# A change to a kernel

A Trainium2 kernel in raw Bass. Each change is traced through the code before it is run; then its result is given, and at the end why.

## The inputs

From the reference program:

~~~python
D_MODEL = 1024
BATCH = 1
SEQ = 256
DEPTH = 2
CTX_LEN = 256
GRID_W = 64
EPS = 1e-6
ROPE_BASE = 10000.0
Q_BLOCK = 128
MLA_HEADS = 8
MLA_Q_RANK = 384
MLA_KV_RANK = 256
MLA_NOPE = 64
MLA_ROPE = 32
MLA_V = 64
MLA_SCALE = (MLA_NOPE + MLA_ROPE) ** -0.5
GLA_HEADS = 4
GLA_DK = 64
GLA_DV = 128
GLA_GATE_RANK = 16
GLA_GATE_TAU = 16.0
GLA_CHUNK = 64
GLA_QK_W = GLA_HEADS * GLA_DK
GLA_V_W = GLA_HEADS * GLA_DV
NA_HEADS = 8
NA_HEAD_DIM = 64
NA_KH = 8
NA_KW = 16
NA_W = NA_HEADS * NA_HEAD_DIM
NA_SCALE = NA_HEAD_DIM ** -0.5
FFN_HIDDEN = ((8 * D_MODEL + 3 * 256 - 1) // (3 * 256)) * 256
N_BRANCH = 3
MLA_OUT_W = MLA_HEADS * MLA_V
A_SPLITS = (MLA_Q_RANK, MLA_KV_RANK, MLA_ROPE)
B_SPLITS = (GLA_QK_W, GLA_QK_W, GLA_V_W, GLA_V_W, GLA_GATE_RANK, GLA_GATE_RANK)
C_SPLITS = (NA_W, NA_W, NA_W)
GROUP_SPLITS = (sum(A_SPLITS), sum(B_SPLITS), sum(C_SPLITS), N_BRANCH * D_MODEL)
IN_WIDTH = sum(GROUP_SPLITS)
_first_inputs = first_inputs
HEAD_DIM = 64
WINDOW = 128
def setup_inputs(seed=0):
    out = dict(first_inputs(seed))
    for name, value in second_inputs(seed + 1).items():
        if name != "x":
            out[name + "_2"] = value
    return out
def setup_inputs(seed=0):
    import zlib
    import numpy as np
    out = dict(_drawn_inputs(seed))
    spreads = {}
    factors = {'diff_subln_g_2': 8.0, 'swa_sink_2': 8.0}
    for name, (base, spread) in spreads.items():
        noise = np.random.default_rng([zlib.crc32(name.encode()), seed]).standard_normal(out[name].shape)
        drawn = base * np.exp(spread * noise) if base else spread * noise
        out[name] = __import__('jax').numpy.asarray(drawn.astype(out[name].dtype))
    for name, factor in factors.items():
        out[name] = (out[name] * factor).astype(out[name].dtype)
    return out
~~~

## The kernel

This version passes the check below. Parts that the changes do not touch are left out, as marked.

~~~python
import math
from contextlib import ExitStack, contextmanager
import numpy as np
import concourse.bass as bass
from concourse import mybir
F32, F32R, BF16, I32 = mybir.dt.float32, mybir.dt.float32r, mybir.dt.bfloat16, mybir.dt.int32
ALU, ACT, AX = mybir.AluOpType, mybir.ActivationFunctionType, mybir.AxisListType
P = 128
D, KD = 1024, 8
S, T = 256, 512
L = 2
QR, KVR, NOPE, ROPE, HD = 384, 256, 64, 32, 64
# ... lines 13 to 90 left out
    def at(self, label, turn=None):
        if self.known is None:
            return self.sem, 1
        base, per, n = self.known[label]
        if turn is None:
            return self.sem, base + per * (n - 1)
        return self.sem, turn * per + base if per else base
def program(nc, a, out, known):
    signals = {}
    with ExitStack() as stack:
# ... lines 101 to 118 left out
        dve_done, pool_done = signal("dve_done"), signal("pool_done")
# ... lines 120 to 134 left out
        def at(offset, name, shape, dt=F32):
            n = int(np.prod(shape[1:])) * (2 if dt == BF16 else 4)
            t = nc.alloc_sbuf_tensor_at(name, shape, dt, offset=offset)
            return t, offset + ((n + 31) // 32) * 32
# ... lines 139 to 147 left out
        narrow = (at(x_place + 192, "xh_n", [P, KD, T], F32R)[0], at(x_place + KD * T * 4 + 192, "xl_n", [P, KD, T], F32R)[0])
        place[0] += 192
        par = sb("par", [P, 2 * P + 48])
        mod = sb("mod", [P, 2 * L, 48])
        cpad = sb("cpad", [P, 8, 32])
        mul = sb("mul", [P, 2, 8])
        ones = sb("ones", [P, P])
        eps = sb("eps", [P, 4])
        zero = sb("zero", [P, 32], BF16)
        ones_b = ones[:].bitcast(BF16)[:, 0:P]
        zeros = zero[:].unsqueeze(1).broadcast_to([P, 16, 32])
        bands = nc.dram_tensor("bias_bands", (L, 7, HEADS, GRID_W, GRID_W), F32, kind="Internal").ap()
        cst = sb("cst", [P, N_CONST1])
        gln = sb("gln", [P, L, P])
        wg = sb("wg", [P, 512])
        stat = sb("stat", [P, T])
        sq = sb("sq", [P, 2, T])
        y = sb("y", [P, 12, T])
        scratch = place[0]
        y_at = scratch - 12 * T * 4
# ... lines 168 to 174 stand in the diff
            return cst[0:rows, o:o + n]
        def col(name, k):
            return par[:, PAR[name][0] + k:PAR[name][0] + k + 1]
        psum = stack.enter_context(nc.psum_tensor("psum", [P, 8, 512], F32))
        bank = [psum[:, b, :] for b in range(8)]
        ident = const("ident")
        o = scratch
        xtok, o = at(o, "xtok", [P, 4, D])
        ptok, o = at(o, "ptok", [P, 3, P])
        o = scratch
        vtok, o = at(o, "vtok", [P, 4, 512])
        qdh, o = at(o, "qdh", [P, 3, T], F32R)
        qdl, o = at(o, "qdl", [P, 3, T], F32R)
        kvh, o = at(o, "kvh", [P, 2, T], F32R)
        kvl, o = at(o, "kvl", [P, 2, T], F32R)
        kr, _ = at(y_at + 11 * T * 4, "kr", [P, T])
        o_att = o
        qt, o = at(o, "qt", [P, 2, T])
        kt, o = at(o, "kt", [P, 2, T])
        pr, o = at(o, "pr", [P, 2, T])
# ... lines 195 to 206 left out
        ktok, _ = at(y_at + 8 * T * 4, "ktok", [P, 4, S])
# ... lines 208 to 354 left out
        def mods(n):
            segments.append((0, len(mod_at), [(2048, mod_panel(MOD_ORDER[len(mod_at) + i])) for i in range(n)]))
            for _ in range(n):
                raws.append(("m", len(mod_at)))
                mod_at.append(len(raws) - 1)
# ... lines 360 to 378 left out
                line(*body(4, 0))
            line(ffn_out_panel(w_out, 10, 0))
            return first
        base = {}
        for l in range(L):
            w = a["w_in"][l]
            up = (full(a["mla_w_q_up"][l], 3, 0, 384), full(a["mla_w_kv_up"][l], 2, 0, D), full(a["mla_w_q_up"][l], 3, 384, 384))
            if l == 0:
                base["mla", l] = len(sizes)
                for j in range(4):
                    mods(2)
                    line((2 * N_DOWN, lambda it, w=w, j=j: [((N_DOWN * i, 1, N_DOWN), rows(w, 2 * j + i, 1)[:, :, 0:N_DOWN]) for i in range(2)]))
                line(*up)
            else:
                base["mla", l] = line(full(w, 8, C_KV, 256), full(w, 8, C_KR - 64, QH), full(w, 8, 256, P), full(w, 8, 0, 256), *up)
            if l == 0:
                mods(9)
            base["gla", l] = line(full(w, 8, C_GQ, 256))
            if l == 0:
                mods(14)
# ... lines 399 to 404 stand in the diff
            base["na", l] = line(qk[0], v[0], qk[1], qk[2], v[1])
            if l == 0:
# ... lines 407 to 413 stand in the diff
                base["ffn", l, part] = ffn_panels(a["w_ffn_in"][l], a["w_ffn_out"][l])
        for l in range(L):
            base["ffn1", l] = ffn_panels(a["ffn1_w_in_2"][l], a["ffn1_w_out_2"][l])
            base["win2", l] = line(*[full(a["w_in_2"][l], 8, 256 * j, 256) for j in WIN2_ORDER])
            base["out2", l] = line(*[full(a["w_out_2"][l], 8, 256 * j, 256) for j in range(4)])
            base["ffn2", l] = ffn_panels(a["ffn2_w_in_2"][l], a["ffn2_w_out_2"][l], last=l == L - 1)
        N_PANELS = len(sizes)
        def load_raw(sp, parts, r, per, it):
            slot = r % 3
            if r >= 3:
                kind, n = raws[r - 3]
                if kind == "w":
                    sp.wait_ge(lo_ready, it * per + (n + 1))
                    sp.wait_ge(lo_ready_pool, it * per + (n + 1))
                else:
                    sp.wait_ge(mod_used, n + 1)
                    if per:
                        sp.wait_ge(lo_ready, it * per + (raws[r][1] - 2))
                        sp.wait_ge(lo_ready_pool, it * per + (raws[r][1] - 2))
            parts = parts(it)
# ... lines 434 to 442 left out
        def split_act(act, p0, per=0, it=0, turns=1):
# ... lines 444 to 460 left out
        def split_dve(dve, p0, per=0, it=0, turns=1):
            split_lo(dve, lo_ready, lambda n: (0, dve_cols(n)), p0, per, it, turns)
        def split_pool(pool, p0, per=0, it=0, turns=1):
            split_lo(pool, lo_ready_pool, lambda n: (dve_cols(n), n), p0, per, it, turns)
        def open_panel(pe, p0, per=0, it=0):
# ... lines 466 to 484 left out
        def squares_at(k, cols):
            if cols.stop - cols.start == S:
                return sq[:, k // 2 % 2, S * (k % 2):S * (k % 2) + S], 4
            return sq[:, k % 2, cols], 2
        def pe_sum(pe, tag, nk, bk, cols, ks=None):
            for k in ks or range(nk):
                pe.wait_ge(*act_done.at((tag, "sq", k)))
                pe.matmul(bank[bk][:, cols], ones[:], squares_at(k, cols)[0], start=k == 0, stop=k == nk - 1
                          ).then_inc(*pe_done.tick((tag, "sum", k)))
        def act_squares(act, tag, srcs, cols, eps_i, n_feat, bk, ready):
            for k, s_ in enumerate(srcs):
# ... lines 496 to 499 left out
                act.activation(dst, s_, ACT.Square).then_inc(*act_done.tick((tag, "sq", k)))
            act.wait_ge(*pe_done.at((tag, "sum", len(srcs) - 1)))
            act.activation(stat[:, cols], bank[bk][:, cols], ACT.Sqrt, bias=eps[:, eps_i:eps_i + 1],
                           scale=1.0 / n_feat).then_inc(*act_done.tick((tag, "std")))
        def dve_rstd(dve, tag, cols, of=stat):
# ... lines 505 to 510 left out
            return T if l < L - 1 else S
        def mla_items(l):
            lat = [(hd, q, 0, T) for hd in range(HEADS) for q in range(2)]
            ctx = [(hd, q, S, S) for hd in range(HEADS) for q in (2, 3)] if l < L - 1 else []
            return sorted(lat + ctx)
        def down_done(eng, l, g):
            tg, p0 = ("mla", l), base["mla", l]
            used = {5: 4} if l == 0 else {1: 1, 2: 2, 3: 3, 5: 4}
            if g in used:
                eng.wait_ge(panel_used, p0 + used[g])
            else:
                eng.wait_ge(*pe_done.at((tg, "mm", g)))
        def qk_done(eng, l, hd):
            if hd == HEADS - 1:
                eng.wait_ge(panel_used, base["mla", l] + 7)
            else:
                eng.wait_ge(*pe_done.at((("mla", l), "qk", hd)))
        LATENTS = ((0, "kv", 0), (1, "kv", 1), (3, "q", 2), (4, "q", 0), (5, "q", 1))
        def square_of(name, k):
            return {("kv", 0): sq[:, 0], ("kv", 1): sq[:, 1], ("q", 2): prt[:, 0], ("q", 0): prt[:, 1], ("q", 1): qt[:, 0]}[name, k]
        def latent(l, name):
# ... lines 532 to 537 stand in the diff
        def na_items(l):
            return [(2 * j + b, q) + ((0, T) if q < 2 else (S, S)) for j in range(4) for q in range(mix_tokens(l) // P) for b in range(2)]
        class Unit:
            def __init__(self, kind, j, panel, ends, parts, cost):
                self.kind, self.j, self.panel, self.ends, self.parts, self.cost, self.done = kind, j, panel, ends, parts, cost, None
        def na_plan(l):
            wide_q = mix_tokens(l) == T
            def q_of(j, p):
                return Unit("q", j, p, False, 4 if wide_q else 2, 1.36)
            def k_of(j, p):
                return Unit("k", j, p, True, 4, 1.36)
# ... lines 549 to 556 stand in the diff
                        m += 1
                    with_mods += order[i:i + 1]
# ... lines 559 to 565 stand in the diff
                n = max(at_least, int(spent / sum(cost) * steps))
                if i is None:
                    while n % per == 3 and n >= per or any(x[1] is None for x in plan[n]):
                        n += 1
                elif i == u.parts - 1:
                    u.done = n
                at_least = n
                plan[n].append((u, i))
                spent += c
            for u in units:
                assert u.done <= (2 * per + 1 if u.kind == "v" else per * u.j - 2), (l, u.kind, u.j, u.done)
            for u, w in zip(units, units[2:]):
                assert u.done < next(n for n in range(len(plan)) if (w, 0) in plan[n])
            return units, plan
        plans = [na_plan(l) for l in range(L)]
        def splits_at(l, n):
            units, plan = plans[l]
# ... lines 583 to 589 stand in the diff
            return sum(1 for step_ in plans[0][1][:n] for _, i in step_ if i is None)
        @block.tensor
        def _(pe):
            xh, xl = wide
            def proj_f(p, cols, width, n0, n, nk, rhs_h, rhs_l, dst, fresh=None):
                hi, lo = whi[p % 3], wlo[p % 3]
                v = [t[:, 0:nk * width].rearrange("p (k n) -> p k n", k=nk)[:, :, n0:n0 + n] for t in (hi, lo)]
                return three(pe, dst, [(v[0][:, k, :], v[1][:, k, :], rhs_h[:, k, cols], rhs_l[:, k, cols])
                                       for k in range(nk)], fresh=fresh)
            def proj_t(p, tok, nk, lhs_h, lhs_l, dst, view):
                vh, vl = view(whi[p % 3]), view(wlo[p % 3])
                last = None
                for k in range(nk):
                    c = slice(P * tok, P * tok + P)
                    pe.matmul(dst, lhs_h[:, k, c], vh(k), start=k == 0, stop=False, skip_group_check=True)
                    pe.matmul(dst, lhs_h[:, k, c], vl(k), start=False, stop=False, skip_group_check=True)
                    last = pe.matmul(dst, lhs_l[:, k, c], vh(k), start=False, stop=k == nk - 1, skip_group_check=True)
                return last
            pe.wait_ge(*pool_done.at("setup"))
            pe.wait_ge(*loaded.at("first"))
            pe.transpose(bank[0][:, 0:P], ptok[:, 0, :], ident).then_inc(*pe_done.tick("par first"))
            def mod_sum(m):
                pe.wait_ge(*dve_done.at(("mod", "rows", m)))
                for i in range(2):
                    x = pe.matmul(bank[7][:, 384 + 2 * i:386 + 2 * i], mrows(m)[:, P * i:P * i + P], const("sel"), start=True, stop=True)
                x.then_inc(*pe_done.tick(("mod", "sum", m)))
            def mod_rows(m):
                r = mod_at[m]
                if m:
                    pe.wait_ge(*dve_done.at(("mod", "vectors", m - 1)))
                pe.wait_ge(landed[r % 3], 48 * (r // 3 + 1))
                for k in range(8):
                    b0 = 32 * (k % 4)
                    x = pe.matmul(bank[7][b0:b0 + 32, 0:S], cpad[:, k, :], raw[r % 3][:, S * k:S * k + S],
                                  start=k < 4, stop=k >= 4, skip_group_check=True, tile_position=(0, b0))
                x.then_inc(mod_used, 1)
# ... lines 626 to 639 left out
            mod_rows(0)
            pe_sum(pe, ("norm1", 0), 8, 6, slice(0, T), range(0, 2))
            mod_sum(0)
            mod_rows(1)
            pe_sum(pe, ("norm1", 0), 8, 6, slice(0, T), range(2, 4))
            mod_sum(1)
            pe_sum(pe, ("norm1", 0), 8, 6, slice(0, T), range(4, 8))
            end("pe", "load")
            def down_k(k):
                p = k // 2
                pe.wait_ge(*dve_done.at((("norm1", 0), "lo", k)))
                return [w_[p % 3][:, N_DOWN * (k % 2):N_DOWN * (k % 2) + N_DOWN] for w_ in (whi, wlo)]
            def down_tile(g, k, hi, lo):
                c0, n = DOWN_TILES[g]
                dst = bank[g][0:n, :]
                pe.matmul(dst, hi[:, c0:c0 + n], xh[:, k, :], start=k == 0, stop=False, skip_group_check=True)
                pe.matmul(dst, hi[:, c0:c0 + n], xl[:, k, :], start=False, stop=False, skip_group_check=True)
                return pe.matmul(dst, lo[:, c0:c0 + n], xh[:, k, :], start=False, stop=k == 7, skip_group_check=True)
            pe.wait_ge(*dve_done.at("par"))
            for j in range(1, 4):
                mod_rows(2 * j)
                open_panel(pe, j - 1)
# ... lines 662 to 674 stand in the diff
                for i, (n0, n) in enumerate(tiles):
                    g = g0 + i
                    if g >= len(banks):
                        pe.wait_ge(*dve_done.at((l_tag, "ev", g - len(banks))))
                    m = proj_f(p, cols, width, n0, n, nk, rhs_h, rhs_l, bank[banks[g % len(banks)]][0:n, cols],
                               fresh=fresh if i == 0 else None)
                    if i == len(tiles) - 1:
                        m.then_inc(panel_used, 1)
                    else:
                        m.then_inc(*pe_done.tick((l_tag, "mm", g)))
                return g0 + len(tiles)
            def generic_t(l_tag, p, toks, g0, banks=(4, 5, 6, 7)):
                open_panel(pe, p)
                for i, t in enumerate(toks):
                    g = g0 + i
                    if g >= len(banks):
                        pe.wait_ge(*dve_done.at((l_tag, "ev", g - len(banks))))
                    m = proj_t(p, t, 8, xh, xl, bank[banks[g % len(banks)]][:, 0:256],
                               lambda w_: (lambda k: w_[:, 256 * k:256 * k + 256]))
                    if i == len(toks) - 1:
# ... lines 695 to 784 left out
            for l in range(L):
# ... lines 786 to 788 left out
                def token_sums(name, ks):
                    cols, _, _, _, b = latent(l, name)
                    for n, k in enumerate(ks):
                        pe.wait_ge(*act_done.at(((tg, name), "sq", k)))
# ... lines 793 to 800 left out
                def kv_norm():
                    if l == 0:
                        pe.wait_ge(*dve_done.at(("mod", "vectors", 7)))
# ... lines 804 to 848 left out
                def mla_heads(hd):
# ... lines 850 to 863 left out
                    if hd >= 2 and l == 0:
                        pe.wait_ge(*dve_done.at(("mod", "vectors", 8 + 3 * (hd - 1) - 1)))
# ... lines 866 to 895 left out
                def between(n):
                    if l == 0 and mod_in_mla(n) is not None:
                        if n % 4 == 2:
                            pe.wait_ge(*dve_done.at((tg, "kt", min(n // 4 + 1, HEADS - 1))))
                        mod_rows(mod_in_mla(n))
                def after(n):
                    if l == 0 and mod_in_mla(n) is not None:
                        mod_sum(mod_in_mla(n))
# ... lines 904 to 907 left out
                p0 = base["gla", l]
                stage(pe, "pe", tg, ("mla", l))
                g = generic_f(tg, p0, [(0, P), (P, P)], 8, 256, slice(0, T), xh, xl, 0)
                g = generic_f(tg, p0 + 1, [(0, P), (P, P)], 8, 256, slice(0, T), xh, xl, g)
                g = generic_t(tg, p0 + 2, range(4), g)
                g = generic_t(tg, p0 + 3, range(4), g)
                g = generic_f(tg, p0 + 4, [(0, 32)], 8, 32, slice(0, T), xh, xl, g)
                OT = TM // P
                for t in range(OT):
                    pe.matmul(bank[t], ones_b, zeros, start=True, stop=True)
                pe.wait_ge(*dve_done.at((tg, "ev", g - 1)))
                pe.wait_ge(*loaded2.at(("wg", l)))
                pe.wait_ge(*pool_done.at((tg, "ones")))
                for t in range(4):
                    if t >= 2:
                        pe.wait_ge(*dve_done.at((tg, "negabs", t - 2)))
                    pe.matmul(bank[4 + t % 2], lr[0:33, P * t:P * t + P], wg[0:33, :], start=True, stop=True
                              ).then_inc(*pe_done.tick((tg, "z", t)))
                    if t >= 2:
                        pe.wait_ge(*dve_done.at((tg, "ktok", t - 2)))
# ... lines 928 to 933 stand in the diff
                    pe.wait_ge(*dve_done.at((tg, "la", 3)))
                    if d:
                        pe.wait_ge(*dve_done.at(((tg, "f"), "end")))
                        pe.wait_ge(*act_done.at(((tg, "f"), "rem", 3)))
                    for f in range(2):
                        for t in range(4):
# ... lines 940 to 946 stand in the diff
                                  start=True, stop=True).then_inc(*pe_done.tick((dt_, "rem", t)))
                    pe.wait_ge(*dve_done.at((dt_, "kinv")))
                    pe.wait_ge(*act_done.at((dt_, "expn", 1)))
                    def within(t):
                        if t == 1:
                            pe.wait_ge(*act_done.at((dt_, "rem", 3)))
                        elif t >= 2:
                            pe.wait_ge(*dve_done.at((dt_, "att", t - 2)))
                        for hd in range(4):
                            b0 = 64 * (hd % 2)
                            m = pe.matmul(bank[4 + 2 * (t % 2) + hd % 2][:, P * (hd // 2):P * (hd // 2) + P],
                                          kinv[b0:b0 + 64, hd // 2, P * t:P * t + P],
                                          qdec[b0:b0 + 64, hd // 2, P * t:P * t + P], start=True, stop=True)
                        m.then_inc(*pe_done.tick((dt_, "att", t)))
                    within(0)
                    for t in range(OT):
                        if t + 1 < OT:
                            within(t + 1)
                        pe.wait_ge(*dve_done.at((dt_, "att", t)))
                        for hd in range(4):
# ... lines 967 to 974 left out
                            m = pe.matmul(bank[4 + n % 2][b0:b0 + 64, P * (hd // 2):P * (hd // 2) + P],
                                          kend[r:r + 64, t, 64 * hd:64 * hd + 64], gv[r:r + 64, t, P * hd:P * hd + P],
                                          start=True, stop=True)
                        m.then_inc(*pe_done.tick((dt_, "kv", n)))
                    def gate(i, j):
                        if i == 0:
                            open_panel(pe, p0 + 5 + j)
                        if i >= 2 and j == 0:
                            pe.wait_ge(*act_done.at((tg, "silu", i - 2)))
                        m = proj_t(p0 + 5 + j, i, 8, xh, xl, bank[6 + i % 2][:, 256 * j:256 * j + 256],
                                   lambda w_: (lambda k: w_[:, 256 * k:256 * k + 256]))
                        if i == OT - 1:
                            m.then_inc(panel_used, 1)
                        elif j:
                            m.then_inc(*pe_done.tick((tg, "gate", i)))
                    pe.wait_ge(*dve_done.at((dt_, "kend", 3)))
                    outer(0)
                    for n, chunk in enumerate(order):
                        t, r = chunk // 2, 64 * (chunk % 2)
                        if n < 6:
# ... lines 995 to 1000 stand in the diff
                            pe.wait_ge(*dve_done.at((dt_, "state", n - 1)))
                        if t < OT and n:
                            for f in range(2):
                                m = pe.matmul(bank[t][r:r + 64, S * f:S * f + S], qdec[:, f, 64 * chunk:64 * chunk + 64],
                                              state[:, n % 2, f, :], start=False, stop=False, skip_group_check=True)
# ... lines 1006 to 1011 stand in the diff
                def qk_part(p, half, cols, k0, k1, dst):
                    v = [w_[:, 1024 * half:1024 * half + 1024].rearrange("p (k n) -> p k n", k=8) for w_ in (whi[p % 3], wlo[p % 3])]
                    return three(pe, dst, [(v[0][:, k, :], v[1][:, k, :], xh[:, k, cols], xl[:, k, cols]) for k in range(k0, k1)], start=k0 == 0)
                def v_part(p, tok, k0, k1, dst):
                    c = slice(P * tok, P * tok + P)
                    for k in range(k0, k1):
                        vh, vl = [w_[:, 256 * k:256 * k + 256] for w_ in (whi[p % 3], wlo[p % 3])]
                        pe.matmul(dst, xh[:, k, c], vh, start=k == 0, stop=False, skip_group_check=True)
                        pe.matmul(dst, xh[:, k, c], vl, start=False, stop=False, skip_group_check=True)
                        m = pe.matmul(dst, xl[:, k, c], vh, start=False, stop=k == 7, skip_group_check=True)
                    return m
                def v_head(t):
                    if t < OT:
                        pe.wait_ge(*dve_done.at((of_gla, "gn", t)))
                    m = v_part(p0 + 1, t, 0, 8, bank[t][:, 0:S])
                    if t < 3:
                        m.then_inc(*pe_done.tick((tg, "mm", "v0", t)))
                    else:
                        m.then_inc(panel_used, 1)
                open_panel(pe, p0)
# ... lines 1032 to 1051 left out
                def fill(u, i):
                    if i is None:
                        if mods_turned[0] is not None:
                            pe.wait_ge(*act_done.at((tg, "turned", mods_turned[0])))
                        mod_rows(u)
                        return
                    x = units.index(u)
                    b = bank[(2, 6)[x % 2]]
                    if i == 0:
                        if x == 0 or units[x - 1].panel != u.panel:
                            open_panel(pe, p0 + u.panel)
                        if x >= 2:
                            w_ = units[x - 2]
                            pe.wait_ge(*(dve_done if w_.kind == "k" else act_done).at((tg, "ev", w_.kind, w_.j)))
                    k0, k1 = 8 // u.parts * i, 8 // u.parts * (i + 1)
                    if u.kind == "v":
                        m = v_part(p0 + u.panel, u.j, k0, k1, b[:, 0:S])
                    else:
                        cols = slice(0, TM if u.kind == "q" else T)
                        m = qk_part(p0 + u.panel, int(u.kind == "k"), cols, k0, k1, b[:, cols])
                    if k1 == 8 and u.ends:
                        m.then_inc(panel_used, 1)
                    elif k1 == 8:
                        m.then_inc(*pe_done.tick((tg, "mm", u.kind, u.j)))
                def turn_na(j):
                    pe.wait_ge(*dve_done.at((tg, "y", per * (j + 1) - 1)))
# ... lines 1078 to 1084 stand in the diff
                    mods_turned[0] = j
                mods_turned = [None]
                pe.wait_ge(*dve_done.at((tg, "ev", "k", 0)))
                pe.wait_ge(*act_done.at((tg, "ev", "v0", 3)))
                for n in range(N + 3):
                    if n < N and n % 2 == 0:
                        if n % per == 0 and n:
                            pe.wait_ge(*act_done.at((tg, "ev", "q", n // per)))
                            pe.wait_ge(*dve_done.at((tg, "ev", "k", n // per)))
                        scores(n)
                        scores(n + 1)
                    half = (len(plan[n]) + 1) // 2
                    for u, i in plan[n][:half]:
                        fill(u, i)
                    if 2 <= n <= N + 1:
                        j = n - 2
                        pe.wait_ge(*act_done.at((tg, "exp", j)))
                        if j >= 2:
                            pe.wait_ge(*act_done.at((tg, "pt", j - 2)))
                        nk_ = na_list[j][3]
                        for c in range(nk_ // P):
# ... lines 1106 to 1121 left out
                    for u, i in plan[n]:
                        if i is None:
                            mod_sum(u)
# ... lines 1125 to 1359 left out
        def _(act):
# ... lines 1361 to 1436 left out
            for l in range(L):
# ... lines 1438 to 1440 left out
                def hi_of(k):
                    act.wait_ge(*dve_done.at((tg, "t", k)))
                    for kind, c in KINDS:
                        m = act.activation(xh[:, k, c], hn[:, k, c], ACT.Identity, bias=mod[:, 2 * l + kind, k:k + 1])
# ... lines 1445 to 1466 left out
                def square_latent(g, name, k):
                    cols, _, _, _, _ = latent(l, name)
                    act.wait_ge(*dve_done.at(((tg, name), "lo", k)))
                    act.activation(square_of(name, k)[:, cols], bank[g][:, cols], ACT.Square).then_inc(*act_done.tick(((tg, name), "sq", k)))
# ... lines 1471 to 1640 left out
                norm_hi(tg, 8, lambda k, c: h_n[:, k % 3, c], lambda k, c: xh[:, k, c],
                        lambda k: [(c, mod[:, 2 * l + kind, 24 + k:25 + k]) for kind, c in KINDS[:TM // S]], None)
# ... lines 1643 to 1765 left out
        def _(dve):
# ... lines 1767 to 1772 left out
            def mod_vectors(m):
                l_, n = MOD_ORDER[m] // 24, 2 * (MOD_ORDER[m] % 24)
                o_ = PAR["b_mod"][0] + 48 * l_ + n
                dve.wait_ge(*pe_done.at(("mod", "sum", m)))
                dve.tensor_tensor(mod[:, 2 * l_:2 * l_ + 2, n:n + 2], bank[7][:, 384:388].rearrange("p (n v) -> p v n", v=2),
                                  par[:, o_:o_ + 2].unsqueeze(1).broadcast_to([P, 2, 2]), ALU.add
                                  ).then_inc(*dve_done.tick(("mod", "vectors", m)))
            def mod_rows(m):
                dve.wait_ge(mod_used, m + 1)
                dve.tensor_copy(mrows(m)[:, 0:S], bank[7][:, 0:S]).then_inc(*dve_done.tick(("mod", "rows", m)))
# ... lines 1783 to 1791 left out
            def norm_1(l):
                tg = ("norm1", l)
                def factors(k0, k1):
                    w0 = PAR["norm1_w"][0] + 8 * l
                    for v in range(2):
                        m = dve.scalar_tensor_tensor(mul[:, v, k0:k1], mod[:, 2 * l + v, 8 + k0:8 + k1], 1.0, par[:, w0 + k0:w0 + k1], ALU.add, ALU.mult)
                    m.then_inc(*dve_done.tick((tg, "mul", k0)))
                    dve.wait_ge(*dve_done.at((tg, "mul", k0)))
                def scaled(k):
                    for kind, c in KINDS:
                        m = dve.scalar_tensor_tensor(hn[:, k, c], h[:, k, c], mul[:, kind, k:k + 1], stat[:, c], ALU.mult, ALU.mult)
                    m.then_inc(*dve_done.tick((tg, "t", k)))
                def lo_of(k):
                    dve.wait_ge(*act_done.at((tg, "hi", k)))
                    for kind, c in KINDS:
                        m = dve.scalar_tensor_tensor(xl[:, k, c], hn[:, k, c], mod[:, 2 * l + kind, k:k + 1], xh[:, k, c].bitcast(F32),
# ... lines 1808 to 1818 left out
                for j in range(4):
                    for m in (2 * j, 2 * j + 1):
                        mod_rows(m)
                        mod_vectors(m)
                    if j == 0:
                        dve_rstd(dve, tg, slice(0, T))
                    dve.wait_ge(*dve_done.at(("mod", "vectors", 2 * j + 1)))
# ... lines 1826 to 1831 left out
            def modulated_norm(tg, l, tile0, cols_n):
                w = "norm1_w" if tile0 == 0 else "norm2_w"
                for v in range(2):
                    m = dve.scalar_tensor_tensor(mul[:, v, :], mod[:, 2 * l + v, tile0 + 8:tile0 + 16], 1.0,
# ... lines 1836 to 1839 left out
                for k in range(9):
                    if k < 8:
                        if k >= 3:
                            dve.wait_ge(*dve_done.at((tg, "lo", k - 3)))
                        for kind, c in KINDS[:cols_n // S]:
                            m = dve.scalar_tensor_tensor(h_n[:, k % 3, c], h[:, k, c], mul[:, kind, k:k + 1], stat[:, c],
                                                         ALU.mult, ALU.mult)
                        m.then_inc(*dve_done.tick((tg, "t", k)))
                    if k:
                        j = k - 1
                        dve.wait_ge(*act_done.at((tg, "hi", j)))
                        for kind, c in KINDS[:cols_n // S]:
                            m = dve.scalar_tensor_tensor(xl[:, j, c], h_n[:, j % 3, c], mod[:, 2 * l + kind, tile0 + j:tile0 + j + 1],
# ... lines 1853 to 1950 left out
            for l in range(L):
# ... lines 1952 to 2009 left out
                def heads(hd):
# ... lines 2011 to 2016 left out
                    dve.tensor_tensor(qt[0:QH, hd % 2, 0:TM], bank[6][0:QH, 0:TM], stat[0:QH, 0:TM], ALU.mult).then_inc(*dve_done.tick((tg, "q", hd)))
# ... lines 2018 to 2033 left out
                def between(n):
                    if l == 0 and mod_in_mla(n) is not None:
                        mod_rows(mod_in_mla(n))
                def after(n):
                    if l == 0 and mod_in_mla(n) is not None:
                        mod_vectors(mod_in_mla(n))
# ... lines 2040 to 2049 left out
                for j in range(5):
                    step(p0 + j)
                    n = (2, 2, 4, 4, 1)[j]
                    for i in range(n):
                        product(dve, tg, p0 + j, i, n, g)
                        b = bank[4 + g % 4]
                        if j == 0:
                            m = dve.tensor_scalar(gq[:, i, :], b, 64 ** -0.5, None, ALU.mult)
                        elif j == 1:
                            m = dve.tensor_copy(gk[:, i, :], b)
                        elif j < 4:
                            m = dve.tensor_copy(gv[:, i, 256 * (j - 2):256 * (j - 2) + 256], b[:, 0:256])
                        else:
                            m = dve.tensor_copy(lr[0:32, :], b[0:32, :])
                        m.then_inc(*dve_done.tick((tg, "ev", g)))
                        g += 1
                for t in range(4):
                    zb = bank[4 + t % 2]
                    dve.wait_ge(*pe_done.at((tg, "z", t)))
                    dve.tensor_scalar(la[:, t, :], zb, 0.0, None, ALU.min).then_inc(*dve_done.tick((tg, "zmin", t)))
                    dve.wait_ge(*dve_done.at((tg, "zmin", t)))
# ... lines 2071 to 2079 stand in the diff
                        dve.wait_ge(*pe_done.at(((tg, "f"), "from state", 7)))
                    else:
# ... lines 2082 to 2087 stand in the diff
                        dve.wait_ge(*act_done.at((dt_, "expn", f)))
                        m = dve.tensor_tensor(kinv[:, f, :], gk[:, f, :], kinv[:, f, :], ALU.mult)
                    m.then_inc(*dve_done.tick((dt_, "kinv")))
                    for t in range(4):
                        dve.wait_ge(*act_done.at((dt_, "rem", t)))
                        dve.tensor_tensor(kend[:, t, :], kend[:, t, :], ktok[:, t, :], ALU.mult).then_inc(*dve_done.tick((dt_, "kend", t)))
                    mask = const("tri_" + dn).bitcast(I32).unsqueeze(1).broadcast_to([P, 2, P])
                    dve.wait_ge(*dve_done.at((dt_, "state", -1)))
                    for t in range(OT):
                        dve.wait_ge(*pe_done.at((dt_, "att", t)))
                        if t >= 2:
                            dve.wait_ge(*pe_done.at((dt_, "intra", t - 2)))
                        for b in range(2):
                            m = dve.copy_predicated(attm[:, t % 2, :].rearrange("p (f b n) -> p f b n", f=2, b=2)[:, :, b, :], mask,
                                                    bank[4 + 2 * (t % 2) + b][:, 0:S].rearrange("p (f n) -> p f n", f=2))
                        m.then_inc(*dve_done.tick((dt_, "att", t)))
                    order = [4, 5, 6, 7, 0, 1, 2, 3] if d == 0 else [7, 6, 5, 4, 3, 2, 1, 0]
# ... lines 2105 to 2110 stand in the diff
                            dve.wait_ge(*pe_done.at((dt_, "from state", n - 1)))
                        for f in range(2):
                            for b in range(2):
                                q = slice(64 * b, 64 * b + 64)
                                m = dve.scalar_tensor_tensor(state[q, (n + 1) % 2, f, P * b:P * b + P], state[q, n % 2, f, P * b:P * b + P],
# ... lines 2116 to 2121 stand in the diff
                step(p0 + 6)
                dve.wait_ge(*act_done.at((tg, "gstd")))
                dve.reciprocal(gst[:, 0:4 * OT], gst[:, 0:4 * OT]).then_inc(*dve_done.tick((tg, "grstd")))
                dve.wait_ge(*dve_done.at((tg, "grstd")))
                for i in range(OT):
                    for hd in range(4):
                        m = dve.scalar_tensor_tensor(gv[:, i, P * hd:P * hd + P], bank[i][:, P * hd:P * hd + P],
                                                     gst[:, 4 * i + hd:4 * i + hd + 1], gln[:, l, :], ALU.mult, ALU.mult)
                    m.then_inc(*dve_done.tick((tg, "gn", i)))
                    dve.wait_ge(*dve_done.at((tg, "gn", i)))
                    dve.wait_ge(*act_done.at((tg, "silu", i)))
                    dve.tensor_tensor(gv[:, i, :], gv[:, i, :], la[:, i, :], ALU.mult).then_inc(*dve_done.tick(((tg, "y"), "ready", i)))
                turn_evac((tg, "y"), range(OT), lambda i, b, src: dve.tensor_copy(y[:, 4:8, P * i:P * i + P], src))
                end("dve", tg)
                tg = ("na", l)
                p0 = base["na", l]
                units, plan = plans[l]
                na_list = na_items(l)
                def evac_k(j, b, p):
                    dve.wait_ge(panel_used, p + 1)
# ... lines 2142 to 2152 left out
                def between(n):
                    for m, i in plan[n]:
                        if i is None:
                            mod_rows(m)
                def after(n):
                    for m, i in plan[n]:
                        if i is None:
                            mod_vectors(m)
# ... lines 2161 to 2197 left out
                for j in range(4):
                    step(base[tg] + j)
                    for i in range(2):
                        g = 2 * j + i
                        product(dve, tg, base[tg] + j, i, 2, g)
                        for kind, cc in KINDS[:TM // S]:
                            m = dve.scalar_tensor_tensor(h[:, g, cc], bank[4 + g % 4][:, cc], mod[:, 2 * l + kind, 16 + g:17 + g],
# ... lines 2205 to 2212 left out
                for part in range(TM // S):
# ... lines 2214 to 2217 left out
                    for k in range(8):
                        accumulated(tg, k)
                        cc = KINDS[part][1]
                        dve.scalar_tensor_tensor(h[:, k, cc], bank[k // 2][:, S * (k % 2):S * (k % 2) + S],
                                                 mod[:, 2 * l + part, 40 + k:41 + k], h[:, k, cc], ALU.mult, ALU.add
# ... lines 2223 to 2227 left out
            for k in range(9):
                if k < 8:
                    dve.scalar_tensor_tensor(h[:, k, 0:S], h[:, k, 0:S], col("final_norm_w", k), stat[:, 0:S], ALU.mult, ALU.mult
# ... lines 2231 to 2276 left out
            def layer_norm_dve(tg, last=False):
# ... lines 2278 to 2281 left out
                for k in range(9):
                    if k < 8:
                        dve.scalar_tensor_tensor(h[:, k, 0:S], h[:, k, 0:S], col("ln_g_2", ln_col(tg) + k), stat[:, 0:S], ALU.mult, ALU.mult
# ... lines 2285 to 2623 left out
~~~

## The check

Each version is built for the chip and then run in the instruction-level simulator with its race detector on. The run must end, and the outputs must be finite and agree with the reference within bounds. A version can fail by a data race, a semaphore race, a deadlock, NaN or inf, wrong values, a read of memory that it has not written, or a refusal by the build. The simulator fills memory that was never written with NaN and refuses most reads of bytes that still belong to an earlier tile.

## Change 1, to the kernel above

~~~diff
--- before.py
+++ after.py
@@ -168,7 +168,7 @@
         hn, _ = at(y_at, "hn", [P, KD, T])
         mrows_1, _ = at(y_at + KD * T * 4, "mrows_1", [P, S])
         def mrows(m):
-            return mrows_1 if m < 8 else sq[:, 0, 0:S]
+            return mrows_1 if m < 8 or 31 <= m < 39 else sq[:, 0, 0:S]
         gates, _ = at(y_at - 3 * T * 4, "gates", [P, 3, T])
         def const(name, rows=P):
             o, n = CONST[name]
@@ -399,6 +399,8 @@
             line(full(w, 8, C_GK, 256), full(w, 8, C_GV, 256),
                                   full(w, 8, C_GV + 256, 256), full(w, 8, C_LR, 32), full(w, 8, C_GG, 256),
                                   full(w, 8, C_GG + 256, 256))
+            if l == 0:
+                mods(8)
             qk = [(2048, lambda it, w=w, j=j: [((0, 8, P), rows(w, 0, 8)[:, :, C_NQ + P * j:C_NQ + P * j + P]),
                                                ((1024, 8, P), rows(w, 0, 8)[:, :, C_NK + P * j:C_NK + P * j + P])]) for j in range(4)]
             v = [full(w, 8, C_NV + 256 * j, 256) for j in range(2)]
@@ -407,7 +409,7 @@
                 mods(3)
             line(qk[3])
             if l == 0:
-                mods(14)
+                mods(6)
             base["merge", l] = loop(8, *merge_panels(l))
             base["out", l] = line(*[full(a["w_out"][l], 8, 256 * j, 256) for j in range(4)])
             for part in range(2 if l == 0 else 1):
@@ -532,6 +534,7 @@
             if name == "q":
                 return slice(0, mix_tokens(l)), qdh, qdl, stat, 6
             return slice(0, T), kvh, kvl, stat2, 7
+        MODS_IN_SCAN = {0: 33, 1: 34, 2: 35, 3: 36, 5: 37, 7: 38}
         def mod_in_mla(n):
             head, turn = divmod(n - 2, 4)
             return 8 + 3 * head + turn if 2 <= n < 32 and turn < 3 else None
@@ -549,8 +552,8 @@
             units = [q_of(1, 2), k_of(1, 2), q_of(2, 3), k_of(2, 3)] + [Unit("v", t, 4, t == 3, 2, 1.45) for t in range(4)] + [q_of(3, 5), k_of(3, 5)]
             order = [(u, i) for u in units for i in range(u.parts)]
             if l == 0:
-                mods_at = {2: 1, 4: 1, 6: 1, 10: 1, 14: 1, 26: 1, 28: 1, 30: 1, 32: 9}
-                with_mods, m = [], 31
+                mods_at = {2: 1, 4: 1, 6: 1, 10: 1, 14: 1, 26: 1, 28: 1, 30: 1, 32: 1}
+                with_mods, m = [], 39
                 for i in range(len(order) + 1):
                     for _ in range(mods_at.get(i, 0)):
                         with_mods.append((m, None))
@@ -559,7 +562,7 @@
                 assert m == 48
                 order = with_mods
             cost = [1.8 if i is None else u.cost for u, i in order]
-            steps = 28 if l == 0 else 11
+            steps = 24 if l == 0 else 11
             per = len(na_items(l)) // 4
             plan, spent, at_least = [[] for _ in range(4 * per + 3)], 0.0, 0
             for (u, i), c in zip(order, cost):
@@ -583,7 +586,7 @@
             used = {u.panel: u.done + 1 for u in units if u.ends}
             ready = {2: 1, 3: used[2], 4: used[3], 5: used[4]}
             if l == 0:
-                for j, m in ((4, 15), (5, 16)):
+                for j, m in ((4, 7), (5, 8)):
                     ready[j] = max(ready[j], next(x for x in range(len(plan)) if mods_by(x) >= m))
             return [j for j in ready if ready[j] == n]
         def mods_by(n):
@@ -662,13 +665,14 @@
                 hi, lo = down_k(2 * j - 2)
                 for g in range(6):
                     down_tile(g, 2 * j - 2, hi, lo)
-                mod_sum(2 * j)
-                mod_rows(2 * j + 1)
+                    if g == 2:
+                        mod_sum(2 * j)
+                        mod_rows(2 * j + 1)
+                mod_sum(2 * j + 1)
                 hi, lo = down_k(2 * j - 1)
                 for g in range(6):
                     m = down_tile(g, 2 * j - 1, hi, lo)
                 m.then_inc(panel_used, 1)
-                mod_sum(2 * j + 1)
             end("pe", ("norm1", 0))
             def generic_f(l_tag, p, tiles, nk, width, cols, rhs_h, rhs_l, g0, banks=(4, 5, 6, 7), fresh=None):
                 open_panel(pe, p)
@@ -928,6 +932,11 @@
                     for f in range(2):
                         m = pe.transpose(bank[6 + t % 2][:, f * P:(f + 1) * P], gk[:, f, P * t:P * t + P], ident)
                     m.then_inc(*pe_done.tick((tg, "ktok", t)))
+                if l == 0:
+                    pe.wait_ge(*dve_done.at((tg, "ktok", 3)))
+                    mod_rows(31)
+                    mod_sum(31)
+                    mod_rows(32)
                 for d, dn in enumerate("fb"):
                     dt_ = (tg, dn)
                     pe.wait_ge(*dve_done.at((tg, "ktok", 3)))
@@ -940,7 +949,11 @@
                             m = pe.matmul(bank[4 + f][:, P * t:P * t + P], la[:, t, S * d + P * f:S * d + P * f + P],
                                           const("tri_" + dn), start=True, stop=True)
                         m.then_inc(*pe_done.tick((dt_, "cum", f)))
+                        if l == d == f == 0:
+                            mod_sum(32)
                     for t in range(4):
+                        if l == d == 0 and t == 1:
+                            pe.wait_ge(*dve_done.at(("mod", "vectors", 32)))
                         if t >= 2:
                             pe.wait_ge(*act_done.at((dt_, "rem", t - 2)))
                         pe.matmul(bank[6 + t % 2][:, 0:S], const("strict_" + dn), la[:, t, S * d:S * d + S],
@@ -995,6 +1008,8 @@
                             if n:
                                 pe.wait_ge(*dve_done.at((dt_, "state", n - 1)))
                             outer(n + 1)
+                        if l == d == 0 and n in MODS_IN_SCAN:
+                            mod_rows(MODS_IN_SCAN[n])
                         if d and n < 2 * OT:
                             gate(n // 2, n % 2)
                         if n:
@@ -1006,6 +1021,8 @@
                             m.then_inc(*pe_done.tick((dt_, "from state", n)))
                         else:
                             pe_done.mark((dt_, "from state", n))
+                        if l == d == 0 and n in MODS_IN_SCAN:
+                            mod_sum(MODS_IN_SCAN[n])
                 of_gla = tg
                 tg = ("na", l)
                 p0 = base["na", l]
@@ -1078,7 +1095,7 @@
                     if j:
                         pe.wait_ge(*act_done.at((tg, "turned", j - 1)))
                     if l == 0:
-                        pe.wait_ge(*dve_done.at(("mod", "vectors", 30 + mods_by(per * (j + 1) + 4))))
+                        pe.wait_ge(*dve_done.at(("mod", "vectors", 38 + mods_by(per * (j + 1) + 4))))
                     for q in range(OT):
                         m = pe.transpose(bank[7][:, P * q:P * q + P], nytok[:, q, P * j:P * j + P], ident)
                     m.then_inc(*pe_done.tick((tg, "turn", j)))
@@ -2071,9 +2088,14 @@
                     dve.scalar_tensor_tensor(ez[:, t, :], la[:, t, :], 2.0, zb, ALU.mult, ALU.subtract).then_inc(*dve_done.tick((tg, "negabs", t)))
                     dve.wait_ge(*pe_done.at((tg, "ktok", t)))
                     dve.tensor_copy(ktok[:, t, :], bank[6 + t % 2][:, 0:S]).then_inc(*dve_done.tick((tg, "ktok", t)))
+                if l == 0:
+                    mod_rows(31)
+                    mod_vectors(31)
                 for t in range(4):
                     dve.wait_ge(*act_done.at((tg, "ln", t)))
                     dve.tensor_tensor(la[:, t, :], la[:, t, :], ez[:, t, :], ALU.subtract).then_inc(*dve_done.tick((tg, "la", t)))
+                if l == 0:
+                    mod_rows(32)
                 for d, dn in enumerate("fb"):
                     dt_ = (tg, dn)
                     if d:
@@ -2082,6 +2104,8 @@
                         dve.wait_ge(*dve_done.at((tg, "la", 3)))
                     dve.memset(attm[:], 0.0).then_inc(*dve_done.tick((dt_, "zero")))
                     dve.memset(state[:], 0.0).then_inc(*dve_done.tick((dt_, "state", -1)))
+                    if l == d == 0:
+                        mod_vectors(32)
                     for f in range(2):
                         dve.wait_ge(*act_done.at((dt_, "expp", f)))
                         dve.tensor_tensor(qdec[:, f, :], gq[:, f, :], expc[:, f, :], ALU.mult)
@@ -2105,6 +2129,9 @@
                     for n, chunk in enumerate(order):
                         c_ = 64 * chunk + (63 if d == 0 else 0)
                         if n == 7:
+                            if l == d == 0:
+                                mod_rows(MODS_IN_SCAN[n])
+                                mod_vectors(MODS_IN_SCAN[n])
                             break
                         dve.wait_ge(*pe_done.at((dt_, "kv", n)))
                         if n >= 2:
@@ -2116,6 +2143,9 @@
                                                              expc[q, f, c_:c_ + 1], bank[4 + n % 2][q, P * f:P * f + P], ALU.mult, ALU.add)
                         m.then_inc(*dve_done.tick((dt_, "state", n)))
                         dve.wait_ge(*dve_done.at((dt_, "state", n)))
+                        if l == d == 0 and n in MODS_IN_SCAN:
+                            mod_rows(MODS_IN_SCAN[n])
+                            mod_vectors(MODS_IN_SCAN[n])
                         if d and n == 3:
                             step(p0 + 5)
                     dve_done.mark((dt_, "end"))
~~~

### Trace

1. Hunks in order.
 - `mrows`: m in 31..38 moves from `sq[:, 0, 0:S]` to `mrows_1`.
 - Panel list: `mods(8)` after the GLA panels; the trailing `mods(14)` becomes `mods(6)`.
 - `MODS_IN_SCAN`: turns 0,1,2,3,5,7 map to m = 33..38.
 - `na_plan`: m starts at 39, nine modulation items, `steps` 24.
 - `splits_at`: thresholds 15, 16 become 7, 8.
 - PE down projection: `mod_sum`/`mod_rows` move between tiles (bank 7).
 - PE GLA: m = 31, 32 before the scan and around `cum`/`rem`; 33..38 inside scan d = 0.
 - `turn_na`: base 30 becomes 38.
 - DVE: matching `mod_rows`/`mod_vectors` calls.

2. Counts. Mods issued are 8 + 9 + 14 + 8 + 3 + 6 = 48. `mods_at` now sums to 9, and 39 + 9 = 48 meets `assert m == 48`. For the panel after the last six mods, three raws back is the seventh of the nine NA mods, so threshold 7 matches, and 8 for the next one. In `turn_na`, 38 + count names the last m of the count, since the first is 39. These agree.

3. Raw slots (r % 3). Mod 31 follows the seven GLA panels, so its slot predecessor is panel p0+4, which is consumed before `z`. Mods 32 and 33 follow p0+5 and p0+6, whose splits go through `step`; that body is left out. Mod 34 needs mod 31 used, and so on. The first NA panel needs mod 36 used (PE, d = 0, n = 3). DVE's `step(p0 + 5)` comes at d = 1, n = 3, later. The ACT place of that split is left out, so whether ACT could block early cannot be settled here.

4. Down projection, j = 1. PE issues `mod_rows(2)`, tiles 0..2, `mod_sum(2)`, `mod_rows(3)`, tiles 3..5, `mod_sum(3)`, then `down_k(1)`. DVE at the top of j = 1 does rows 2, vectors 2, rows 3, vectors 3, which needs only those PE items. Tiles use banks 0..5 and the mods bank 7. No cycle appears in the printed lines.

5. Bank 7 before the scan. `ktok` for t = 1, 3 uses bank 7; PE waits on `(tg, "ktok", 3)` before `mod_rows(31)`. `mod_rows(32)` waits on vectors 31 by its own `("mod", "vectors", m - 1)`. `rem` at t = 1 writes bank 7, but PE first waits on vectors 32. DVE posts rows 32 after the `la` loop and vectors 32 after the memsets; PE's `mod_sum(32)` comes after `cum` 0. Every wait can be met.

6. Bank 7 in the scan. `within(t)` for odd t uses banks 6 and 7; PE has waited on `(dt_, "att", 3)` before the chunk loop, so DVE's reads of `within(3)` are finished. `outer` uses banks 4 and 5, `gate` runs only for d = 1. n = 0: PE `outer(1)`, `mod_rows(33)`, mark, `mod_sum(33)`; DVE state 0, rows 33, vectors 33. n = 3: `mod_rows(36)` waits on vectors 35, which DVE did at n = 2. n = 7: PE waits on state 6, and DVE serves m = 38 just before its `break`. No bank conflict and no deadlock in this handshake.

7. The row buffer itself. `mrows_1, _ = at(y_at + KD * T * 4, "mrows_1", [P, S])` with KD = 8, T = 512 lies at y_at + 16384 bytes, length 256 · 4 = 1024. Who else is there during GLA? `ktok, _ = at(y_at + 8 * T * 4, "ktok", [P, 4, S])` starts at y_at + 16384, length 4096. So `mrows_1` is exactly `ktok[:, 0, :]`. For m < 8 no conflict arose, because that happens in the first norm, before `ktok` is written. For 31..38, is `ktok` still live?

8. DVE order: `dve.tensor_copy(ktok[:, t, :], ...)` for t = 0..3, then `mod_rows(31)` copies bank 7 into `mrows_1`, replacing tokens 0..127 of the keys. `mod_rows(32)` does so again. Later `dve.tensor_tensor(kend[:, t, :], kend[:, t, :], ktok[:, t, :], ALU.mult)` reads t = 0 in d = 0 and again in d = 1. No printed line rewrites `ktok`. In d = 0 the read finds the rows of mod 32; in d = 1 it finds those of mod 38.

9. Is it a race as well? The write of 31 waits on `mod_used`, which PE raises after its wait on `ktok` 3. The write of 32 follows vectors 31, hence PE's read. The kend read at t = 0 waits on ACT `rem` 0, which depends on PE work issued after `mod_sum(32)`, itself waiting on rows 32. Writes 33..38 come behind `kv` n, and PE's `outer(0)` waited on `kend` 3. The d = 1 read comes after vectors 38 in the same chain. The accesses are ordered; the bytes are simply wrong.

10. Effect. `kend[:, 0, :]` feeds `outer` for chunks 0 and 1. In d = 0 the order is 4, 5, 6, 7, 0, 1, 2, 3, so the states read by chunks 1, 2, 3 contain modulation partial sums in place of keys. In d = 1 chunk 1's contribution reaches chunk 0. These are the 256 latent tokens that produce the output. The overwritten values are finite matmul results, written memory, so neither NaN nor an unwritten read follows. All tensors are fixed-address, so no tile release is involved.

11. Weighing. The overwrite of `ktok[:, 0, :]` is certain on every schedule and ordered by semaphores, so it shows only in the final comparison. A hang through the hidden ACT split order is only possible and rests on unseen lines. The forecast is finite but wrong outputs.

Verdict before the run: it gives wrong values (chance of passing: 4 in 100).

### Result

The version read memory that it had not written, or went out of bounds.

~~~text
RuntimeError: Attempt to read data for sbuf tensor ktok_100 (id: 57) accessed memory that's potentially conflicting with
  - mrows_1_77 (line 137, 
~~~

## Trying a fix

Steps 7 and 8 found it: `ktok` and `mrows_1` share y_at + 16384. The simulator refuses the `ktok_100` read because the later-written `mrows_1_77` lies over its first 1024 bytes; the message's line 137, cut there, belongs to `mrows_1_77`. Mods 31 to 38 need another row buffer.

~~~diff
--- before.py
+++ after.py
@@ -169,5 +169,5 @@
         mrows_1, _ = at(y_at + KD * T * 4, "mrows_1", [P, S])
         def mrows(m):
-            return mrows_1 if m < 8 or 31 <= m < 39 else sq[:, 0, 0:S]
+            return mrows_1 if m < 8 else sq[:, 0, 0:S]
         gates, _ = at(y_at - 3 * T * 4, "gates", [P, 3, T])
         def const(name, rows=P):
~~~

`mrows` again gives mods 31 to 38 `sq[:, 0, 0:S]`, as mods 8 to 30 and 39 to 47 have, so nothing writes over `ktok` and the moved schedule stays. The printed chain orders each reuse of the row. No space is added. The main risk is a left-out GLA tensor or ACT scratch write on `sq` during the forward scan; the unseen ACT split order is a smaller one. Chance of passing: 60 in 100.

The patched version failed with a data race.

~~~text
RaceCondition: Single-core race (core 0)
WRITE(state_108) without proper synchronization with prior op WRITE(sq_74) which is DVE instruction #315, but this WRITE is only synchronized with DVE instructions through #314.
Prior Instruction I-15758 : DVE TensorCopy wait:S[mod_used]>=33 out=[dt.float32@sq_74_set:[[1024, 128], [1, 256]]] in=[dt.float32@psum_set+3584:[[4096, 128], [1, 256]]]  update:S[dve_done]++1
Current Instruction I-15761 : DVE Memset out=[dt.float32@state_108_set:[[1024, 128], [1, 1024]]] mode=Const constant=0  update:S[dve_done]++1
~~~

### A second try, on top of the first

The run shows that the first patch fell short: the `ktok` fault is gone, but `sq` was the wrong home for most of these rows. `state_108` occupies bytes of `sq_74`. The prior instruction, I-15758, waits for `mod_used` 33, so it is `mod_rows(32)`, DVE #315. The current one, I-15761, is the memset of `state`, synchronized with DVE only through #314; `mod_vectors(32)`, whose wait would cover #315, comes after it. Rows 33 to 37 in `sq` would also overwrite the live state during the forward scan. Mods 31 and 32 can keep `sq` if `mod_vectors(32)` precedes the memsets. Mods 33 to 38 need bytes dead in that scan: `kinv` is last read by `within(3)`, before the chunk loop, and is refilled for d = 1 only after the next `cum`.

~~~diff
--- before.py
+++ after.py
@@ -169,4 +169,6 @@
         mrows_1, _ = at(y_at + KD * T * 4, "mrows_1", [P, S])
         def mrows(m):
+            if 33 <= m < 39:
+                return kinv[:, 0, 0:S]
             return mrows_1 if m < 8 else sq[:, 0, 0:S]
         gates, _ = at(y_at - 3 * T * 4, "gates", [P, 3, T])
@@ -2103,8 +2105,8 @@
                     else:
                         dve.wait_ge(*dve_done.at((tg, "la", 3)))
+                    if l == d == 0:
+                        mod_vectors(32)
                     dve.memset(attm[:], 0.0).then_inc(*dve_done.tick((dt_, "zero")))
                     dve.memset(state[:], 0.0).then_inc(*dve_done.tick((dt_, "state", -1)))
-                    if l == d == 0:
-                        mod_vectors(32)
                     for f in range(2):
                         dve.wait_ge(*act_done.at((dt_, "expp", f)))
~~~

`mod_vectors(32)` waits for the PE sum that waited for rows 32, so the memset follows both the write and its read. That sum needs `cum` 0 and `la` 3, not the memsets, so no cycle arises. `mod_used` 34 follows every forward read of `kinv`, and `mod_sum(38)` precedes the PE work that lets ACT refill it. Risks left are a hidden dtype or alias of `kinv`, and the unseen ACT split order. Chance of passing: 80 in 100.

The patched version passed the check.

The run confirms the two hunks together; neither was run alone, nor was the patched version run on a chip. They cure the fault: no row lands on `ktok` or on live `state`, and the tensor engine runs all eight mods at the points where the change put them. The memsets of `attm` and `state` now wait for `mod_sum(32)`, an overlap given up. That `kinv` "is refilled for d = 1 only after the next `cum`" rests on left-out ACT lines.

## Why change 1 failed

The check itself decides the first fault: it refuses most reads of bytes that another tensor has since taken. Before the change no modulation row was written between the filling of `ktok` and its last read.

The second fault, in the first patch, has another rule: a write over SBUF bytes that an earlier instruction wrote needs a wait or an explicit drain that covers that instruction, whatever the names and on one engine too. Nothing before the memset of `state` waited for the tensor engine's `mod_sum(32)` to have read the row, so the memset could also zero a row still to be summed. Before the change no such row was pending there.

A chip would be harmed (not run). By the printed addresses the product would take modulation sums for the keys of tokens 0 to 127, and the scan would carry them on.

The trace in hindsight. Steps 7 and 8 found the cause. Step 10 went wrong in turning it into an outcome: "The overwritten values are finite matmul results, written memory, so neither NaN nor an unwritten read follows. All tensors are fixed-address, so no tile release is involved."

It assumed that ownership of bytes is checked only where a pool releases a tile. The stated check has no such limit: the simulator "refuses most reads of bytes that still belong to an earlier tile". `nc.alloc_sbuf_tensor_at(name, shape, dt, offset=offset)` makes `ktok` and `mrows_1` two named tensors over the same bytes, so a read under one name after a write under the other falls under that rule. Step 11 repeated the error in "it shows only in the final comparison": the run stops at the first such read.

Step 9's ordering argument fits the absence of a race report in the first run, which reached only as far as the refused read. The other suspicion, a hang through the activation engine's split order, was left open; the patched version keeps the panel order and those splits, and it passed.

To carry over. When a change sends writes to a tensor placed at a fixed offset, list every other tensor name over those bytes and ask which is still to be read. In this simulator most such reads are refused at once, before any output is compared. Ask the same of the bytes that a repair moves the writes to, and ask also whether a wait orders the next write of those bytes behind the moved write and behind its reader.
